# A change to a kernel

A Trainium2 kernel in Tile for eight cores. Each change is traced through the code before it is run; then its result is given, and at the end why.

## The inputs

From the reference program:

~~~python
D_MODEL = 1024
BATCH = 1
SEQ = 256
DEPTH = 2
HEAD_DIM = 64
A_HEADS = 4
A_WIDTH = A_HEADS * HEAD_DIM
B_WIDTH = 256
SHORT_CONV = 3
C_WIDTH = 256
CONF_CONV = 31
D_Q_HEADS = 8
D_KV_HEADS = 2
D_GROUP = D_Q_HEADS // D_KV_HEADS
D_WIDTH = D_Q_HEADS * HEAD_DIM
D_KV_WIDTH = D_KV_HEADS * HEAD_DIM
WINDOW = 128
Q_BLOCK = 128
N_BRANCH = 4
REL_BUCKETS = 32
REL_MAX_DIST = 128
PLE_DIM = 256
D_FF = 2816
EPS = 1e-6
NEG_INF = -1e30
A_QKV_END = 3 * A_WIDTH
A_F_END = A_QKV_END + A_HEADS
B_END = A_F_END + 3 * B_WIDTH
C_END = B_END + 2 * C_WIDTH
D_END = C_END + D_WIDTH + 2 * D_KV_WIDTH
N_IN = D_END + N_BRANCH * D_MODEL
kernel_name = 'hybrid_gated_parallel_mixer'
_drawn_inputs = setup_float32
def setup_float32(seed: int = 0) -> dict:
    key = jax.random.key(0)
    ks = iter(jax.random.split(key, 48))
    def nrm(shape, scale):
        return scale * jax.random.normal(next(ks), shape, jnp.float32)
    def gain(shape):
        return 1.0 + nrm(shape, 0.05)
    D, F = D_MODEL, D_FF
    return {
        'x': nrm((BATCH, SEQ, D), 1.0),
        'p': nrm((DEPTH, BATCH, SEQ, PLE_DIM), 1.0),
        'ffn1_norm_pre': gain((DEPTH, D)),
        'ffn1_w_gu': nrm((DEPTH, D, 2 * F), D ** -0.5),
        'ffn1_w_down': nrm((DEPTH, F, D), F ** -0.5),
        'ffn1_norm_post': gain((DEPTH, D)),
        'mix_norm_pre': gain((DEPTH, D)),
        'w_in': nrm((DEPTH, D, N_IN), D ** -0.5),
        'b_forget': 3.0 + nrm((DEPTH, A_HEADS), 1.0),
        'b_gate': nrm((DEPTH, N_BRANCH * D), 0.1),
        'conv_short': nrm((DEPTH, SHORT_CONV, B_WIDTH), SHORT_CONV ** -0.5),
        'conv_dw': nrm((DEPTH, CONF_CONV, C_WIDTH), CONF_CONV ** -0.5),
        'conv_dw_bias': nrm((DEPTH, C_WIDTH), 0.02),
        'conv_ln_gain': gain((DEPTH, C_WIDTH)),
        'conv_ln_bias': nrm((DEPTH, C_WIDTH), 0.02),
        'attn_sinks': nrm((DEPTH, D_Q_HEADS), 0.5),
        'rel_bias': nrm((REL_BUCKETS, D_Q_HEADS), 0.5),
        'w_br_a': nrm((DEPTH, A_WIDTH, D), A_WIDTH ** -0.5),
        'w_br_b': nrm((DEPTH, B_WIDTH, D), B_WIDTH ** -0.5),
        'w_br_c': nrm((DEPTH, C_WIDTH, D), C_WIDTH ** -0.5),
        'w_br_d': nrm((DEPTH, D_WIDTH, D), D_WIDTH ** -0.5),
        'w_o': nrm((DEPTH, D, D), D ** -0.5),
        'mix_norm_post': gain((DEPTH, D)),
        'ffn2_norm_pre': gain((DEPTH, D)),
        'ffn2_w_gu': nrm((DEPTH, D, 2 * F), D ** -0.5),
        'ffn2_w_down': nrm((DEPTH, F, D), F ** -0.5),
        'ffn2_norm_post': gain((DEPTH, D)),
        'ple_norm_gate': gain((DEPTH, D)),
        'w_ple_gate': nrm((DEPTH, D, D), D ** -0.5),
        'w_ple': nrm((DEPTH, PLE_DIM, D), PLE_DIM ** -0.5),
        'ple_norm_post': gain((DEPTH, D)),
    }
def setup_float32(seed=0):
    import zlib
    import numpy as np
    out = dict(_drawn_inputs(seed))
    spreads = {}
    factors = {'conv_dw_bias': 2.863, 'conv_ln_bias': 6.015, 'attn_sinks': 8.0, 'ple_norm_gate': 6.13}
    for name, (base, spread) in spreads.items():
        noise = np.random.default_rng([zlib.crc32(name.encode()), seed]).standard_normal(out[name].shape)
        drawn = base * np.exp(spread * noise) if base else spread * noise
        out[name] = __import__('jax').numpy.asarray(drawn.astype(out[name].dtype))
    for name, factor in factors.items():
        out[name] = (out[name] * factor).astype(out[name].dtype)
    return out
def setup_inputs():
    return {k: jnp.asarray(v).astype(jnp.bfloat16) for k, v in setup_float32(0).items()}
~~~

## The kernel

This version passes the check below. Parts that the changes do not touch are left out, as marked.

~~~python
import math
import numpy as np
import ml_dtypes
import concourse.bass as bass
from concourse import mybir
BF = mybir.dt.bfloat16
F32 = mybir.dt.float32
I32 = mybir.dt.int32
ALU = mybir.AluOpType
AF = mybir.ActivationFunctionType
AX = mybir.AxisListType
ALL = ("core_a", "core_b", "hbm")
D = 1024
FL = 352
A_F = 768
B0 = 772
C0 = B0 + 768
D0 = C0 + 512
G0 = D0 + 768
EPS = 1e-6
NEG = -1e30
WINDOW = (2.6, 1.6)
SHARE = 0.65
DUTY = 0.6
EXL = (2.1, 1.5)
SPD = 1.0
HOP = 0.15
PR = dict(rn0=-3, rn1=-4, h1=1, gates=0, c=1, a=1, d=0, v=2, b=3, uc=-1, qk=0, fin=-1, down=-1, el=0, proj=-1,
          ple=-3, pp=5, pr=3, lag=0.0, keep=0, gwait=0, stag=3.0)
QK1, QK2, T3, TV, GT, F1 = 0, 128, 256, 384, 512, 1024
WIN_N = 1025
# ... lines 32 to 38 left out
        "w_br_c": (None, None, ALL),
        "w_br_d": (None, None, ALL),
        "attn_sinks": (None, ALL),
        "rel_bias": (None, ALL),
        "conv_short": (None, None, ALL),
        "conv_dw": (None, None, ALL),
        "conv_dw_bias": (None, ALL),
    }
def _consts():
    ident = np.eye(128, dtype=np.float32)
    j = np.arange(128)[:, None]
    kk = np.arange(256)[None, :]
    tri = (j <= kk).astype(np.float32)
    q = np.arange(128)[:, None]
    k = np.arange(128)[None, :]
    mask = np.where(k <= q, 0.0, NEG).astype(np.float32)
    dm = np.tile(np.eye(32, dtype=np.float32), (4, 1))
    oh = np.zeros((128, 384), dtype=np.float32)
    for i in range(383):
        dist = 255 - i
        if 0 <= dist < 128:
            if dist < 16:
                b = dist
            else:
                val = np.float32(np.log(np.float32(dist) / np.float32(16.0))) / np.float32(math.log(128 / 16)) * np.float32(16)
                b = min(16 + int(val), 31)
            oh[b, i] = 1.0
        else:
            oh[32, i] = NEG
    oh[32, 383] = NEG
    cj = ident - np.float32(1.0 / 256)
    sel = np.zeros((128, 128), dtype=np.float32)
    for r in range(32):
        sel[r, (r // 2) * 8 + 6 + r % 2] = 1.0
    return np.concatenate([ident, tri, mask, dm, oh, cj, sel], axis=1).astype(ml_dtypes.bfloat16)
def kernel(tc, ins, outs):
    nc = tc.nc
    V, S, P, T, SP = nc.vector, nc.scalar, nc.gpsimd, nc.tensor, nc.sync
    GROUPS = [list(range(8))]
    out = outs[0]
    from contextlib import ExitStack
    ctx = ExitStack()
    cst = ctx.enter_context(tc.tile_pool(name="cst", bufs=1))
    wp = ctx.enter_context(tc.tile_pool(name="wp", bufs=1))
    ap2 = ctx.enter_context(tc.tile_pool(name="act", bufs=1))
    hp = ctx.enter_context(tc.tile_pool(name="hp", bufs=2))
    sm = ctx.enter_context(tc.tile_pool(name="sm", bufs=4))
    pb = ctx.enter_context(tc.tile_pool(name="pb", bufs=6, space=bass.MemoryType.PSUM))
    pr_ = ctx.enter_context(tc.tile_pool(name="pr", bufs=1, space=bass.MemoryType.PSUM))
    dr = ctx.enter_context(tc.tile_pool(name="dr", bufs=1, space=bass.MemoryType.DRAM))
    blk = tc.block(name="net", schedule_with_timeline_sim=True)
    blk.__enter__()
    pid = SP.partition_id()
    S.preload_act_table_set("natural_log_exp_and_others")
    xs = cst.tile([32, 1024], BF, name="xs")
    for h in range(2):
        SP.dma_start(out=xs[16 * h:16 * h + 16, :], in_=ins["x"][0, bass.ds(pid * 16 + 128 * h, 16), :])
    tab = nc.inline_tensor(_consts(), name="ktab")
    cid = cst.tile([128, 128], BF, name="cid")
    S.dma_start(out=cid[:], in_=tab[:, 0:128])
    grow0 = cst.tile([16, 128], BF, name="grow0")
    S.dma_start(out=grow0[:], in_=ins["ffn1_norm_pre"].rearrange("l (c p) -> (l c) p", p=128))
    ident = cid[:]
    cn = cst.tile([128, 1184], BF, name="cn")
    P.dma_start(out=cn[:, 128:1184], in_=tab[:, 128:1184])
    tri, cmask = cn[:, 128:384], cn[:, 384:512]
    dmask = cn[:, 512:544]
    cJ, selB = cn[:, 928:1056], cn[0:32, 1056:1184]
    wgu, wdn, win, wbr, wo, wpg, wpl = {}, {}, {}, {}, {}, {}, {}
    bulk = []
    clock, arrive = [3.2], {}
    def ld(out, in_, x=1.0):
        d = SP.dma_start(out=out, in_=in_)
        n = 2
        for v in out.shape:
            n *= v
        cost = n * x / 330e3
        acc = 0.0
        if len(bulk) >= 6:
            for prev, c in reversed(bulk):
                acc += c
                if acc >= WINDOW[1 if 0 in win else 0]:
                    tc.add_manual_dep(d.ins, prev.ins.name,
                                      mybir.DependencyInfo(mybir.DependencyClass.Sync, mybir.DependencyReason.DATA),
                                      reason="pace the weight stream")
                    break
        bulk.append((d, cost))
        clock[0] += cost / SHARE
    def load_gu(f, L):
        t = wp.tile([128, 8, 704], BF, name=f"wgu{f}{L}", tag="wgu", bufs=3)
        src = ins[f"ffn{f}_w_gu"][L].rearrange("(k p) n -> p k n", p=128)
        for o, c in ((0, 0), (352, 2816)):
            for q in range(2):
                ld(t[:, 4 * q:4 * q + 4, o:o + 352], src[:, 4 * q:4 * q + 4, bass.ds(pid * FL + c, FL)])
        wgu[f, L] = t
        arrive["gu", f, L] = clock[0]
    def load_dn(f, L):
        t = wp.tile([128, 3, 1024], BF, name=f"wdn{f}{L}", tag="wdn", bufs=3)
        src = ins[f"ffn{f}_w_down"][L]
        ld(t[:, 0, :], src[0:128, :])
        ld(t[:, 1, :], src[128:256, :])
        ld(t[0:96, 2, :], src[256:352, :])
        wdn[f, L] = t
        arrive["dn", f, L] = clock[0]
    def load_win(L):
        t = wp.tile([128, 8, WIN_N], BF, name=f"win{L}", tag="win")
        src = ins["w_in"][L].rearrange("(k p) n -> p k n", p=128)
        def lw(dst, n, off):
            ld(t[:, :, dst:dst + n], src[:, :, bass.ds(off, n)], 2.2)
        lw(T3, 32, pid * 32 + C0)
        lw(T3 + 32, 32, pid * 32 + (C0 + 256))
        lw(T3 + 64, 32, pid * 32 + (B0 + 256))
        lw(T3 + 96, 32, pid * 32 + (B0 + 512))
        lw(QK1, 64, pid * 64 + D0)
        lw(QK1 + 64, 64, (pid // 2) * 64)
        lw(QK2, 64, (pid // 4) * 64 + (D0 + 512))
        lw(QK2 + 64, 64, (pid // 2) * 64 + 256)
        lw(F1, 1, (pid // 2) + A_F)
        lw(TV + 32, 64, (pid // 4) * 64 + (D0 + 640))
        lw(TV + 96, 32, pid * 32 + 512)
        lw(TV, 32, pid * 32 + B0)
        for b in range(4):
            for q in range(2):
                ld(t[:, 4 * q:4 * q + 4, GT + 128 * b:GT + 128 * b + 128],
                   src[:, 4 * q:4 * q + 4, bass.ds(pid * 128 + (G0 + 1024 * b), 128)], 2.0)
        win[L] = t
        arrive["win", L] = clock[0]
    def load_mix(L):
        t = wp.tile([128, 10, 128], BF, name=f"wbr{L}")
        ld(t[:, 0:4, :], ins["w_br_d"][L].rearrange("(q b) n -> q b n", b=4))
        ld(t[:, 4:6, :], ins["w_br_a"][L].rearrange("(q b) n -> q b n", b=2))
        ld(t[:, 6:8, :], ins["w_br_b"][L].rearrange("(q b) n -> q b n", b=2))
        ld(t[:, 8:10, :], ins["w_br_c"][L].rearrange("(q b) n -> q b n", b=2))
        wbr[L] = t
        t = wp.tile([128, 1024], BF, name=f"wo{L}")
        ld(t[:], ins["w_o"][L])
        wo[L] = t
        arrive["wo", L] = clock[0]
    def load_pg(L):
        t = wp.tile([128, 8, 1024], BF, name=f"wpg{L}")
        src = ins["w_ple_gate"][L].rearrange("(k p) n -> p k n", p=128)
        for q in range(8):
            ld(t[:, q:q + 1, :], src[:, q:q + 1, :])
        wpg[L] = t
        arrive["pg", L] = clock[0]
    def load_pl(L):
        t = wp.tile([128, 2, 1024], BF, name=f"wpl{L}")
        src = ins["w_ple"][L].rearrange("(k p) n -> p k n", p=128)
        for q in range(2):
            ld(t[:, q:q + 1, :], src[:, q:q + 1, :])
        wpl[L] = t
        arrive["pl", L] = clock[0]
    PE_, ACT_, DVE_ = 0, 1, 2
    LAG = PR["lag"]
    class Order:
        def __init__(self, banks):
            self.free = [0.0, 0.0, 0.0]
            self.tasks, self.ev, self.seq = [], {}, 0
            self.banks = [0.0] * banks
            self.last = None
        def add(self, gen, t, prio, parent=None):
            task = dict(gen=gen, t=t, prio=prio, req=None, parent=parent, kids=0, seq=self.seq, val=None)
            task["root"] = parent["root"] if parent else task["seq"]
            self.seq += 1
            self.tasks.append(task)
            self.step(task)
        def step(self, task):
            while True:
                try:
                    req = task["gen"].send(task["val"])
                except StopIteration:
                    self.tasks.remove(task)
                    p = task["parent"]
                    if p is not None:
                        p["kids"] -= 1
                        p["t"] = max(p["t"], task["t"])
                        if p["kids"] == 0:
                            p["req"] = ("go",)
                    return
                task["val"] = None
                k = req[0]
                if k == "set":
                    self.ev[req[1]] = task["t"]
                elif k == "prio":
                    task["prio"] += req[1]
                elif k == "lat":
                    task["t"] += req[1]
                elif k == "fork":
                    task["req"] = ("join",)
                    task["kids"] = len(req[1])
                    for g in req[1]:
                        pr = task["prio"]
                        if isinstance(g, tuple):
                            g, pr = g[0], pr + g[1]
                        self.add(g, task["t"], pr, task)
                    return
                elif k == "give":
                    self.banks.append(task["t"])
                else:
                    task["req"] = req
                    return
        def start(self, task):
            r = task["req"]
            if r[0] == "join":
                return None
            if r[0] == "go":
                return task["t"]
            if r[0] == "wait":
                return max(task["t"], self.ev[r[1]]) if r[1] in self.ev else None
            if r[0] == "bank":
                return max(task["t"], sorted(self.banks)[r[1]]) if len(self.banks) > r[1] else None
            t = task["t"]
            if r[0] == PE_ and task.get("pe") == t:
                t -= HOP
            return max(t, self.free[r[0]])
        def warm(self, s0):
            gap = s0 - self.free[PE_]
            ok = [b for b in self.banks if b <= self.free[PE_]]
            n = int(gap * DUTY / 0.135)
            if n < 1 or not ok or self.free[PE_] < 5.0:
                return
            w = pb.tile([128, 512], F32, name="bank")
            for _ in range(n):
                T.matmul(w[:, 0:256], lhsT=ones[:], rhs=wz[:], start=True, stop=True)
            self.banks.remove(max(ok))
            self.banks.append(self.free[PE_] + 0.135 * n + HOP)
        def run(self):
            while self.tasks:
                best = None
                for task in self.tasks:
                    s0 = self.start(task)
                    if s0 is None:
                        continue
                    lag = LAG if task["req"][0] == PE_ and task["prio"] > 0 and self.last != task["root"] else 0.0
                    key = (max(s0, task["t"] + lag), task["prio"], task["t"], task["seq"])
                    if best is None or key < best[0]:
                        best = (key, task)
                assert best is not None, [(k["req"], k["seq"]) for k in self.tasks]
                (s0, _, _, _), task = best
                r = task["req"]
                task["t"] = s0
                if r[0] == "bank":
                    self.banks.remove(min(self.banks))
                    task["val"] = pb.tile([128, 512], F32, name="bank")
                elif r[0] not in ("go", "wait"):
                    if r[0] == PE_:
                        self.last = task["root"]
                        self.warm(s0)
                    self.free[r[0]] = s0 + r[1]
                    task["t"] = s0 + r[1] + HOP
                    task["pe"] = task["t"] if r[0] == PE_ else None
                self.step(task)
    def mm(n, cols=128):
        return (PE_, n * (cols / 1950.0 + 0.002) * SPD)
    def act(n=128, ps=0):
        return (ACT_, 0.10 + n / 1200.0 - 0.05 * ps)
    def dve(n=128):
        return (DVE_, 0.07 + n / 960.0)
    BANK, LBANK, GIVE = ("bank", 0), ("bank", PR["keep"]), ("give",)
    EX = EXL
    ones = cst.tile([128, 128], BF, name="ones")
    V.memset(ones[:], 1.0)
    onesD = cst.tile([128, 128], BF, name="onesD")
    V.memset(onesD[:], 1.0 / 256)
    nJ = cst.tile([128, 128], BF, name="nJ")
    V.memset(nJ[:], -1.0 / 256)
    wz = cst.tile([128, 256], BF, name="wz")
    V.memset(wz[:], 0.0)
    epsb = cst.tile([128, 1], F32, name="epsb")
    V.memset(epsb[:], EPS)
    gt = cst.tile([128, 8, 2, 8], F32, name="gt")
    g0 = cst.tile([128, 16], F32, name="g0")
    upad, sqpad = [], []
    for h in range(2):
        t = cst.tile([128, 8, 32], BF, name=f"upad{h}")
        V.memset(t[:], 0.0)
        upad.append(t)
        t = cst.tile([128, 8, 32], BF, name=f"sqpad{h}")
        V.memset(t[:], 0.0)
        sqpad.append(t)
    x4s, x3s, vps = [], [], {}
    for L in range(2):
        t = cst.tile([128, 288], BF, name=f"x4{L}")
        V.memset(t[:], 0.0)
        x4s.append(t)
        t = cst.tile([96, 264], BF, name=f"x3{L}")
        V.memset(t[:], 0.0)
        x3s.append(t)
        for h in range(2):
            t = cst.tile([128, 2, 128], BF, name=f"vp{L}{h}")
            V.memset(t[:], 0.0)
            vps[L, h] = t
    def gain(i, L):
        if i == 0:
            return g0[:, 8 * L:8 * L + 8].unsqueeze(2).broadcast_to([128, 8, 16])
        return gt[:, i, L, :].unsqueeze(2).broadcast_to([128, 8, 16])
    def bc(r, n=16):
        return r[:].unsqueeze(1).broadcast_to([128, 8, n])
    def ag(h, dst, src, pattern="R p f -> S p R f", sizes=None):
        with tc.collective(replica_groups=GROUPS, shared_outs=[dst], sems=1, stream=f"h{h}") as cc:
            (recv,) = cc.sems
            inc = cc.remote_dma_broadcast_einops(dst, src, remote_sem=recv, repeat=pattern, sizes=sizes)
            cc.wait_inc(recv, inc, acquire=[dst])
    def a2a(h, dst, src):
        with tc.collective(replica_groups=GROUPS, shared_outs=[dst], sems=1, stream=f"h{h}") as cc:
            (recv,) = cc.sems
            inc = cc.remote_dma_broadcast_einops(dst, src, remote_sem=recv, rearrange="R p S f -> S p R f")
            cc.wait_inc(recv, inc, acquire=[dst])
    hs = [None, None]
    def rstd(s, sq, o, n=16):
        yield mm(8, n)
        for c in range(8):
            T.matmul(s[:, o:o + n], lhsT=ones[:], rhs=sq[:, c, :], start=(c == 0), stop=(c == 7))
        l = sm.tile([128, n], F32, name=f"rs_l{n}", bufs=6)
        yield act(n, 1)
        S.activation(l[:], s[:, o:o + n], AF.Ln, scale=1.0 / D, bias=epsb[:])
        r = sm.tile([128, n], F32, name=f"rs_r{n}", bufs=6)
        yield act(n)
        S.activation(r[:], l[:], AF.Exp, scale=-0.5)
        return r
    def pre_norm(h, gi, L, s, o, dst):
        hv = hs[h]
        sq = ap2.tile([128, 8, 16], BF, name=f"sq{h}")
        hg = ap2.tile([128, 8, 16], F32, name=f"hg{h}")
        yield act()
        S.activation(sq[:], hv[:], AF.Square)
        yield dve()
        V.tensor_tensor(hg[:], hv[:], gain(gi, L), ALU.mult)
        r = yield from rstd(s, sq, o)
        yield dve()
        first[h] = V.tensor_tensor(dst, hg[:], bc(r), ALU.mult)
    def gather_u(h, gi, L, s, o):
        u = ap2.tile([128, 8, 16], BF, name=f"u{h}")
        yield from pre_norm(h, gi, L, s, o, u[:])
        U = ap2.tile([128, 8, 8, 16], BF, name=f"U{h}", tag=f"U{h}")
        ag(h, U[:].rearrange("p r c t -> p r (c t)"), u[:].rearrange("p c t -> p (c t)"))
        yield ("set", ("U", h))
        yield ("lat", EX[L])
        return U
    def reduce_post(h, sA, gi, L, f):
        rv = ap2.tile([128, 8, 128], BF, name=f"rv{h}", tag=f"rv{h}")
# ... lines 380 to 385 left out
        sq = ap2.tile([128, 8, 16], BF, name=f"sq{h}")
        yield act(128, 1)
        S.activation(sq[:], fv, AF.Square)
        fg = ap2.tile([128, 8, 16], F32, name=f"hg{h}")
# ... lines 390 to 392 left out
        t = ap2.tile([128, 8, 16], F32, name=f"pt{h}")
        yield dve()
        V.tensor_tensor(t[:], fg[:], bc(r), ALU.mult)
        hn = hp.tile([128, 8, 16], F32, name=f"h{h}")
# ... lines 397 to 399 left out
    def norm_gather(h, sA, g1, g2, L):
        yield ("prio", RN[h])
        yield from reduce_post(h, sA, g1, L, fb[h])
        U = yield from gather_u(h, g2, L, fb[h], 160)
        yield ("prio", -RN[h])
        return U
    def out_proj(h, lhs, rhs, nk, last=None, res=None):
        sA = ap2.tile([128, 8, 8, 16], BF, name=f"sA{h}", tag=f"sA{h}")
        if res is not None:
            res.append(sA)
        uid[0] += 1
        u = uid[0]
        bk = {}
        def mmul(c0, m, ks):
            for k in ks:
                T.matmul(bk[c0][:, 128 * (m - c0):128 * (m - c0) + 128], lhsT=lhs(m, k), rhs=rhs(k),
                         start=(k == 0), stop=(k == nk - 1))
        def pe():
            groups = ((0, 4), (4, 6), (6, 8))
            early = set()
            if last is not None:
                for c0, c1 in groups:
                    if c0 == 6:
                        bk[c0] = fb[h]
                    else:
                        bk[c0] = yield BANK
                    yield mm(nk - 1)
                    mmul(c0, c0, range(nk - 1))
                yield ("wait", last)
            for c0, c1 in groups:
                if last is None:
                    if c0 == 6:
                        bk[c0] = fb[h]
                    else:
                        bk[c0] = yield BANK
                for m in range(c0, c1):
                    ks = range(nk - 1, nk) if last is not None and m == c0 else range(nk)
                    yield mm(len(ks))
                    mmul(c0, m, ks)
                yield ("set", (u, c0))
        left = {0: 1, 4: 1, 6: 2}
        def evac(b, c0, c1, eng):
            yield ("wait", (u, b))
            src = bk[b][:, 128 * (c0 - b):128 * (c1 - b)].rearrange("p (c s t) -> p s c t", c=c1 - c0, s=8)
            yield act(128 * (c1 - c0)) if eng is S else dve(128 * (c1 - c0))
            (S.copy if eng is S else V.tensor_copy)(sA[:, :, c0:c1, :], src)
            left[b] -= 1
            if left[b] == 0 and b != 6:
                yield GIVE
# ... lines 449 to 451 left out
    RN = (PR["rn0"], PR["rn1"])
    def ffn(h, U, f, L):
        wg, wd = wgu[f, L], wdn[f, L]
        hid = ap2.tile([128, 3, 128], BF, name=f"hid{h}")
# ... lines 456 to 458 left out
        def pe():
            yield ("wait", ("gu", f, L))
            for o, ms in ((0, (0, 1)), (0, (2,)), (352, (0, 1)), (352, (2,))):
                if (o, ms[0]) == (0, 2):
                    b = fb[h]
                else:
                    b = yield BANK
                bk[o, ms[0]] = b
                for m in ms:
                    n = 128 if m < 2 else 96
                    c = 128 * (m - ms[0])
                    for k in range(8):
                        if k % 4 == 0:
                            yield mm(4)
                        T.matmul(b[0:n, c:c + 128], lhsT=wg[:, k, o + 128 * m:o + 128 * m + n],
                                 rhs=U[:, :, k, :], start=(k == 0), stop=(k == 7))
                yield ("set", (u, o, ms[0]))
        def el(m, w):
            n = 128 if m < 2 else 96
            e = ap2.tile([128, w], F32, name=f"fe{h}{m}")
            t = ap2.tile([128, w], F32, name=f"ft{h}{m}")
            yield ("wait", (u, 0, m))
            g = bk[0, m][0:n, 0:w]
            yield act(w, 1)
            S.activation(e[0:n, :], g, AF.Exp, scale=-1.0)
            yield act(w)
            S.activation(e[0:n, :], e[0:n, :], AF.Ln, bias=1.0)
            yield act(w)
            S.activation(e[0:n, :], e[0:n, :], AF.Exp, scale=-1.0)
            yield dve(w)
            V.tensor_tensor(t[0:n, :], e[0:n, :], g, ALU.mult)
            if m == 0:
                yield GIVE
            yield ("wait", (u, 352, m))
            yield dve(w)
            V.tensor_tensor(hid[0:n, :, :].rearrange("p m t -> p (m t)")[:, 128 * m:128 * m + w], t[0:n, :],
                            bk[352, m][0:n, 0:w], ALU.mult)
            yield GIVE
            yield ("set", (u, "hid", m))
        kk = (128, 128, 96)
        def down():
            yield ("wait", (u, "hid", 0))
            yield ("wait", ("dn", f, L))
            return (yield from out_proj(h, lambda m, k: wd[0:kk[k], k, 128 * m:128 * m + 128],
                                        lambda k: hid[0:kk[k], k, :], 3, (u, "hid", 2), res))
        res = []
        yield ("fork", [pe(), (el(0, 256), PR["el"]), (el(2, 128), PR["el"]), (down(), PR["down"])])
        return res[0]
    grow = cst.tile([128, 128], BF, name="grow")
    srow = cst.tile([32, 128], BF, name="srow")
    V.memset(srow[:], 0.0)
    lng = cst.tile([128, 2, 2, 2], BF, name="lng")
    r4 = cst.tile([1, 4], BF, name="r4")
    rel = cst.tile([33, 1], BF, name="rel")
    V.memset(rel[32:33, :], 1.0)
    ps_ = cst.tile([32, 2, 256], BF, name="ps_")
    oh = cst.tile([33, 384], BF, name="oh")
    def small_loads_sp():
        for L in range(2):
            SP.dma_start(out=srow[4 * L:4 * L + 4, :],
                         in_=ins["b_gate"][L, :].rearrange("(b n) -> b n", b=4)[:, bass.ds(pid * 128, 128)])
        SP.dma_start(out=r4[:, 2:4], in_=ins["b_forget"].rearrange("l h -> h l")[bass.ds(pid // 2, 1), :])
        for L in range(2):
            for h in range(2):
                SP.dma_start(out=ps_[16 * h:16 * h + 16, L, :], in_=ins["p"][L, 0, bass.ds(pid * 16 + 128 * h, 16), :])
    gnames = ["ffn1_norm_pre", "ffn1_norm_post", "mix_norm_pre", "mix_norm_post",
              "ffn2_norm_pre", "ffn2_norm_post", "ple_norm_gate", "ple_norm_post"]
    small = [(grow[16 * i:16 * i + 16, :], ins[gnames[i]].rearrange("l (c p) -> (l c) p", p=128)) for i in (1, 2)]
    for L in range(2):
        small.append((srow[8 + 8 * L:8 + 8 * L + 7, :].rearrange("g (j c) -> g j c", j=4),
                      ins["conv_dw"][L, 0:28, :].rearrange("(g j) c -> g j c", j=4)))
        small.append((srow[8 + 8 * L + 7:8 + 8 * L + 8, 0:96].rearrange("g (j c) -> g j c", j=3),
                      ins["conv_dw"][L, 28:31, :].rearrange("(g j) c -> g j c", j=3)))
    NPRE = len(small)
    small += [(grow[16 * i:16 * i + 16, :], ins[gnames[i]].rearrange("l (c p) -> (l c) p", p=128))
              for i in (0, 3, 4, 5, 6, 7)]
    for L in range(2):
        small.append((srow[24 + L:25 + L, 0:96].rearrange("g (j c) -> g j c", j=3), ins["conv_short"][L:L + 1, :, :]))
    small.append((srow[26:28, 0:32], ins["conv_dw_bias"][:, :]))
    small.append((r4[:, 0:2], ins["attn_sinks"].rearrange("l o -> o l")))
    small.append((lng[:, 0], ins["conv_ln_gain"].rearrange("l (q b) -> q l b", b=2)))
    small.append((lng[:, 1], ins["conv_ln_bias"].rearrange("l (q b) -> q l b", b=2)))
    def small_loads(a, b, after=None):
        for o, i in small[a:b]:
            d = P.dma_start(out=o, in_=i)
            if after is not None:
                tc.add_manual_dep(d.ins, after.ins.name,
                                  mybir.DependencyInfo(mybir.DependencyClass.Sync, mybir.DependencyReason.DATA),
                                  reason="behind the first exchange")
    st = cst.tile([128, 32], F32, name="st")
    cdw, csh, bm = [], [], []
    lnn = cst.tile([128, 2, 2, 2], F32, name="lnn")
    lnp = cst.tile([128, 2, 2, 2], F32, name="lnp")
    sc4 = cst.tile([128, 4], F32, name="sc4")
    pT = cst.tile([128, 2, 2, 32], BF, name="pT")
    pn = [None, None]
    def prep_gains():
        b = yield BANK
        yield mm(1)
        T.matmul(b[:, 0:128], lhsT=grow[:], rhs=ident, start=True, stop=True)
        gv = gt[:].rearrange("p n l c -> p n (l c)")
        ptv = b[:, 0:128].rearrange("p (n m) -> p n m", n=8)
        yield dve()
        V.tensor_copy(gv, ptv)
        for i in (1, 5):
            yield dve(16)
            V.tensor_scalar(gv[:, i:i + 1], ptv[:, i:i + 1], 0.5, None, ALU.mult)
        yield GIVE
    def prep_mix():
        b = yield BANK
        yield mm(1)
        T.matmul(b[:, 0:32], lhsT=srow[:], rhs=cid[0:32, 0:32], start=True, stop=True)
        yield dve(32)
        V.tensor_copy(st[:], b[:, 0:32])
        yield dve(8)
        V.tensor_scalar(st[:, 0:8], b[:, 0:8], -1.0, None, ALU.mult)
        yield mm(1)
        T.matmul(b[:, 32:36], lhsT=ones[0:1, :], rhs=r4[:], start=True, stop=True)
        yield dve(8)
        V.tensor_copy(sc4[:], b[:, 32:36])
        yield GIVE
        for L in range(2):
            t = cst.tile([128, 8, 32], BF, name=f"cdw{L}")
            yield dve(256)
            V.tensor_tensor(t[:], dmask.unsqueeze(1).broadcast_to([128, 8, 32]),
                            st[:, 8 + 8 * L:16 + 8 * L].unsqueeze(2).broadcast_to([128, 8, 32]), ALU.mult)
            cdw.append(t)
            t = cst.tile([96, 32], BF, name=f"csh{L}")
            yield dve(32)
            V.tensor_scalar(t[:], cn[0:96, 512:544], st[0:96, 24 + L:25 + L], None, ALU.mult)
            csh.append(t)
        yield dve(8)
        V.tensor_scalar(lnn[:], lng[:], -1.0, None, ALU.mult)
        yield dve(8)
        V.tensor_copy(lnp[:], lng[:])
        yield ("set", "prepc")
        for L in range(2):
            t = cst.tile([128, 257], BF, name=f"bm{L}")
# ... lines 597 to 599 left out
            V.tensor_copy(t[:, 256:257], sc4[:, L:L + 1])
            bm.append(t)
        yield ("set", "prep")
    def prep_p():
        b = yield BANK
        yield mm(4, 32)
        for L in range(2):
            for k in range(2):
                o = 32 * (2 * L + k)
                T.matmul(b[:, o:o + 32], lhsT=ps_[:, L, 128 * k:128 * k + 128], rhs=cid[0:32, 0:32], start=True, stop=True)
        yield dve()
        V.tensor_copy(pT[:].rearrange("p l k t -> p (l k t)"), b[:, 0:128])
        yield GIVE
        yield ("set", "pT")
    def ple_proj(L):
# ... lines 615 to 623 left out
        sq = ap2.tile([128, 8, 32], BF, name="sqp")
        yield act(256)
        S.activation(sq[:], bv, AF.Square)
        pg = ap2.tile([128, 8, 32], F32, name="pgp")
# ... lines 628 to 630 left out
        t = cst.tile([128, 8, 32], F32, name=f"pn{L}")
# ... lines 632 to 637 left out
    GO = (0, 1, 3, 2)
    def mixer(h, U, L):
        w = win[L]
        x4, x3 = x4s[L], x3s[L]
        K = (h, L)
# ... lines 643 to 646 left out
        uc = ap2.tile([128, 8, 128], BF, name=f"uc{h}", tag=f"rv{h}")
        kT = ap2.tile([128, 128], BF, name=f"kT{h}")
        qT = ap2.tile([128, 128], BF, name=f"qT{h}")
        lh = ap2.tile([128, 2, 128], BF, name=f"lh{h}")
        vp = vps[L, h]
        kTs[h], lhs_[h] = kT, lh
        gth = ap2.tile([128, 4, 128], BF, name=f"gth{h}")
        Yc = ap2.tile([128, 2, 128], BF, name=f"Yc{h}")
        Yd = ap2.tile([128, 8, 128], BF, name=f"Yd{h}")
        yc2 = ap2.tile([128, 2, 128], BF, name=f"yc2{h}")
        yps_, fz_ = {}, {}
        def proj(b, o, c0, m):
            for k in range(8):
                T.matmul(b[0:m, o:o + 128], lhsT=w[:, k, c0:c0 + m], rhs=U[:, :, k, :], start=(k == 0), stop=(k == 7))
# ... lines 661 to 680 left out
        def ucopy():
            yield dve(128)
            V.tensor_copy(uc[:, 0:4, :].rearrange("p c (r t) -> p c r t", r=8), U[:, :, 0:4, :].rearrange("p r c t -> p c r t"))
            yield dve(128)
            V.tensor_copy(uc[:, 4:8, :].rearrange("p c (r t) -> p c r t", r=8), U[:, :, 4:8, :].rearrange("p r c t -> p c r t"))
            yield ("set", ("uc", K))
        def gates():
            yield ("wait", (("V", "D", "A")[PR["gwait"]], K))
            gb = yield LBANK
            e = ap2.tile([128, 512], F32, name=f"ge{h}")
# ... lines 691 to 708 left out
        def br_c():
# ... lines 710 to 713 left out
            eb = ap2.tile([32, 128], F32, name=f"eb{h}")
# ... lines 715 to 732 left out
            yc = ap2.tile([32, 128], BF, name=f"yc{h}")
# ... lines 734 to 738 left out
            for s in range(2):
                T.matmul(cb[:, 128 * s:128 * s + 128], lhsT=cJ,
                         rhs=Yc[:, s, :], start=True, stop=False)
                T.matmul(cb[:, 128 * s:128 * s + 128], lhsT=nJ[:], rhs=Yc[:, 1 - s, :], start=False, stop=True)
            sqc = ap2.tile([128, 2, 128], BF, name=f"sqc{h}")
            yield act(256, 1)
# ... lines 745 to 748 left out
            rb = ap2.tile([128, 128], F32, name=f"rb{h}")
# ... lines 750 to 754 left out
            def half(i):
                xc = ap2.tile([128, 128], F32, name=f"xc{h}{i}")
                yield dve()
                V.scalar_tensor_tensor(xc[:], cb[:, 128 * i:128 * i + 128], lnp[:, 0, L, i:i + 1], rb[:], ALU.mult, ALU.mult)
                ec = ap2.tile([128, 128], F32, name=f"ec{h}{i}")
# ... lines 760 to 768 left out
        def br_b():
# ... lines 770 to 773 left out
            cgs = ap2.tile([32, 128], F32, name=f"cgs{h}")
# ... lines 775 to 783 left out
            bgs = ap2.tile([32, 128], F32, name=f"bgs{h}")
# ... lines 785 to 790 left out
            yield mm(1)
            T.matmul(yps[0:32, 128:256], lhsT=csh[L][:], rhs=x3[:, 128 * h:128 * h + 128], start=True, stop=True)
            ybt = ap2.tile([32, 128], BF, name=f"ybt{h}")
            yield dve()
            V.tensor_tensor(ybt[:], yps[0:32, 128:256], bgs[:], ALU.mult)
            yield mm(1)
            T.matmul(yps[:, 0:128], lhsT=selB, rhs=ybt[:], start=True, stop=False)
            yield ("set", ("B", K))
        def qk():
            yield ("wait", ("K", K))
            yield act(128, 1)
            S.activation(qT[:], qb[:, 0:128], AF.Copy, scale=0.125)
            yield act(128, 1)
            S.copy(kT[:], qb[:, 128:256])
            yield GIVE
            yield ("set", ("qk", K))
        def vv():
            yield ("wait", ("F", K))
            nz = sm.tile([128, 1], F32, name="lf_z")
# ... lines 810 to 812 left out
            zm = sm.tile([128, 1], F32, name="lf_m")
            yield dve(8)
            V.scalar_tensor_tensor(zm[:], nz[:], -1.0, nz[:], ALU.mult, ALU.min)
            e = sm.tile([128, 1], F32, name="lf_e")
            yield act(8)
            S.activation(e[:], zm[:], AF.Exp)
            y = sm.tile([128, 1], F32, name="lf_y")
            yield act(8)
            S.activation(y[:], e[:], AF.Ln, bias=1.0)
            nlf = sm.tile([128, 1], F32, name="lf_n")
# ... lines 823 to 829 left out
        def vcopy():
            yield ("wait", ("V", K))
            vf = ap2.tile([128, 128], BF, name=f"vf{h}")
            yield dve()
            V.tensor_copy(vf[:], vb[:, 0:128])
            yield mm(1)
            T.matmul(vb[:, 128:256], lhsT=vf[:], rhs=ident, start=True, stop=True)
            v8 = vp[:].rearrange("k x (p e) -> k x p e", e=8)
            yield dve(64)
# ... lines 839 to 842 left out
        def head(br):
            yield ("wait", ("qk", K))
            yield ("wait", "prep" if br == "d" else ("lh", K))
            s = yield BANK
            x = 0 if br == "d" else 1
            if br == "d":
                n = nk + 1
                yield mm(3 * (h + 1))
                T.matmul(s[:, 0:n], lhsT=ident, rhs=bm[L][:, 256 - nk:257], start=True, stop=False)
            else:
                n = nk
                yield mm(5 * (h + 1))
# ... lines 855 to 862 left out
            mx = sm.tile([128, 1], F32, name="mx")
            yield dve(n)
            V.tensor_reduce(mx[:], s[:, 0:n], AX.X, ALU.max, negate=True)
            pr = ap2.tile([128, 257], BF, name=f"pr{br}{h}")
            ssum = sm.tile([128, 1], F32, name="ssum")
            yield (ACT_, 0.25 + n / 1100.0)
            S.activation(pr[:, 0:n], s[:, 0:n], AF.Exp, bias=mx[:], accum_out=ssum[:])
            ri = sm.tile([128, 1], F32, name="ri")
            yield dve(8)
            V.reciprocal(ri[:], ssum[:])
            dg = ap2.tile([128, 128], BF, name=f"dg{br}{h}")
# ... lines 874 to 876 left out
            for j in range(h + 1):
                T.matmul(s[:, 128 * j:128 * j + 128], lhsT=pr[:, 128 * j:128 * j + 128], rhs=dg[:], start=True, stop=True)
            pts = ap2.tile([128, 256], BF, name=f"pts{br}{h}")
            if br == "d":
                yield act(nk, 1)
                S.copy(pts[:, 0:nk], s[:, 0:nk])
            else:
                yield dve(nk)
                V.tensor_copy(pts[:, 0:nk], s[:, 0:nk])
            yield GIVE
            yield ("wait", ("vp", K))
            yield ("wait", ("B", K) if br == "d" else ("D", K))
            yield mm(h + 1)
            for j in range(h + 1):
                T.matmul(yps_[0][:, 0:128], lhsT=vps[L, j][:, x, :], rhs=pts[:, 128 * j:128 * j + 128],
                         start=False, stop=(br == "a" and j == h))
            yield ("set", ("D", K) if br == "d" else ("A", K))
        def attn():
            yield ("fork", [(head("d"), PR["d"]), (head("a"), PR["a"])])
            yT = ap2.tile([128, 128], BF, name=f"yT{h}")
            yield dve()
            V.tensor_copy(yT[:], yps_[0][:, 0:128])
            ag(h, Yd[:], yT[:], "R (p b) t -> S (R p) b t", dict(b=8))
            yield ("lat", EX[L])
            yield ("set", ("Yd", K))
        def free_qv():
            yield ("wait", ("xb", K))
            yield ("wait", ("glu", K))
            yield GIVE
            for k in ("vp", "lh", "B"):
                yield ("wait", (k, K))
            yield GIVE
        m4 = ap2.tile([128, 4, 128], BF, name=f"m4{h}")
        m1 = ap2.tile([128, 128], BF, name=f"m1{h}")
        bbs = {}
        wb = wbr[L]
        def fin():
# ... lines 914 to 916 left out
            for o, lst in ((0, (4, 5)), (128, (6, 7)), (256, (0, 1, 2, 3))):
                yield mm(len(lst))
                for i, b in enumerate(lst):
                    T.matmul(bb[:, o:o + 128], lhsT=wb[:, b, :], rhs=Yd[:, b, :], start=(i == 0), stop=(i == len(lst) - 1))
            yield ("wait", ("gth", K))
            yield dve(384)
# ... lines 923 to 928 left out
        def gates2():
            yield from gates()
            yield ("set", ("gth", K))
# ... lines 932 to 945 left out
    def ple(h, L, f):
        up, sq = upad[h], sqpad[h]
        hv = hs[h]
        negr = sm.tile([128, 1], F32, name="ple_n")
        b = yield BANK
        def stats():
# ... lines 952 to 958 left out
            l = sm.tile([128, 1], F32, name="ple_l")
            yield act(8)
            S.activation(l[:], f[:, 200:201], AF.Ln, scale=1.0 / D, bias=epsb[:])
            r = sm.tile([128, 1], F32, name="ple_r")
# ... lines 963 to 966 left out
        def gate():
            yield dve()
            V.tensor_tensor(up[:, :, 0:16], hv[:], gain(6, L), ALU.mult)
            yield ("wait", ("pg", L))
            yield mm(8, 256)
            for j in range(4):
                for k in range(8):
                    T.matmul(b[32 * j:32 * j + 32, 0:256], lhsT=up[:, k, :], rhs=wpg[L][:, k, 256 * j:256 * j + 256],
                             start=(k == 0), stop=(k == 7), tile_position=(0, 32 * j))
        yield ("fork", [gate(), stats()])
        tg = ap2.tile([128, 256], BF, name=f"tg{h}")
        pe = ap2.tile([128, 256], F32, name=f"pe{h}")
        yield act(256, 1)
        S.activation(pe[:], b[:, 0:256], AF.Exp, scale=negr[:])
        yield act(256)
        S.activation(pe[:], pe[:], AF.Ln, bias=1.0)
        yield act(256)
        S.activation(tg[:], pe[:], AF.Exp, scale=-1.0)
        yield mm(2)
        for e in range(2):
            T.matmul(b[:, 256 + 128 * e:384 + 128 * e], lhsT=tg[:, 128 * e:128 * e + 128], rhs=ident, start=True, stop=True)
        t = ap2.tile([128, 8, 16], F32, name=f"pt{h}")
        tv = b[:, 256:512].rearrange("p (e j t) -> p e j t", e=2, j=4)
        yield ("wait", f"pn{L}")
        for e in range(2):
            yield dve(64)
            V.tensor_tensor(t[:].rearrange("p (j e) t -> p e j t", e=2)[:, e], tv[:, e, :, 0:16],
                            pn[L][:, :, 16 * h:16 * h + 16].rearrange("p (j e) t -> p e j t", e=2)[:, e], ALU.mult)
        yield GIVE
        hn = hp.tile([128, 8, 16], F32, name=f"h{h}")
        yield dve()
        V.tensor_tensor(hn[:], hs[h][:], t[:], ALU.add)
        hs[h] = hn
    ident = cid[:]
    first = {}
    def stream(h):
        for L in range(2):
            yield ("prio", RN[h])
            U = yield from gather_u(h, 0, L, fb[h], 0)
            yield ("prio", -RN[h])
            sA = yield from ffn(h, U, 1, L)
            U = yield from norm_gather(h, sA, 1, 2, L)
            sA = yield from mixer(h, U, L)
            U = yield from norm_gather(h, sA, 3, 4, L)
            sA = yield from ffn(h, U, 2, L)
            yield ("prio", PR["ple"])
            yield from reduce_post(h, sA, 5, L, fb[h])
            yield from ple(h, L, fb[h])
            yield ("prio", -PR["ple"])
        hb = ap2.tile([128, 8, 16], BF, name=f"hb{h}")
        yield dve()
        V.tensor_copy(hb[:], hs[h][:])
        ob = [None, None]
        ob[0] = yield BANK
        ob[1] = yield BANK
        yield mm(8)
        for c in range(8):
            T.matmul(ob[c // 4][0:16, 128 * (c % 4):128 * (c % 4) + 128], lhsT=hb[:, c, :], rhs=ident, start=True, stop=True)
        ot = ap2.tile([16, 1024], BF, name=f"ot{h}", tag=f"sA{h}")
        yield act(512)
        S.copy(ot[:, 0:512], ob[0][0:16, :])
        yield dve(512)
        V.tensor_copy(ot[:, 512:1024], ob[1][0:16, :])
        yield GIVE
        yield GIVE
        O = ap2.tile([128, 1024], BF, name=f"O{h}", tag=f"U{h}")
        ag(h, O[:], ot[:], "R t f -> S (R t) f")
        SP.dma_start(out=out[0, 128 * h:128 * h + 128, :], in_=O[:])
    def prep():
        yield ("wait", ("U", 1))
        small_loads(NPRE, len(small), first[1])
        yield ("lat", 7.0)
        yield from prep_gains()
        yield ("lat", 2.0)
        yield from prep_mix()
        yield from prep_p()
    def loads():
        load_win(0)
        SP.dma_start(out=base[:], in_=scr[127:127 + 128 * 383].rearrange("(q i) -> q i", i=383)[:, 0:256])
        load_mix(0)
        load_gu(2, 0)
        load_dn(2, 0)
        load_pl(0)
        load_pg(0)
        load_gu(1, 1)
        load_dn(1, 1)
        load_win(1)
        load_mix(1)
        load_gu(2, 1)
        load_dn(2, 1)
        load_pl(1)
        load_pg(1)
    relb = cst.tile([33, 128], BF, name="relb")
    tz = cst.tile([128, 384], BF, name="tz")
    base = cst.tile([128, 256], BF, name="bmb")
    scr = dr.tile([128 * 384], BF, name="scr")
    S.dma_start(out=rel[0:32, :], in_=ins["rel_bias"][:, :])
    S.dma_start(out=oh[:], in_=tab[0:33, 544:928])
    load_gu(1, 0)
    load_dn(1, 0)
    small_loads_sp()
    ms = tc.manual_schedule(engines={mybir.EngineType.PE, mybir.EngineType.Activation, mybir.EngineType.DVE})
    ms.__enter__()
    order = Order(6)
    fb = [pr_.tile([128, 512], F32, name=f"fb{h}") for h in range(2)]
    xp = fb[0]
    wu = pb.tile([128, 512], F32, name="bank")
    for _ in range(10):
        T.matmul(wu[:, 0:256], lhsT=ones[:], rhs=wz[:], start=True, stop=True)
    tzp = pb.tile([128, 512], F32, name="bank")
    V.tensor_copy(relb[:], rel[:].broadcast_to([33, 128]))
    T.matmul(xp[:, 256:272], lhsT=grow0[:], rhs=cid[0:16, 0:16], start=True, stop=True)
    V.tensor_copy(g0[:], xp[:, 256:272])
    for c in range(8):
        T.matmul(xp[:, 32 * c:32 * c + 32], lhsT=xs[:, 128 * c:128 * c + 128], rhs=cid[0:32, 0:32], start=True, stop=True)
    for h in range(2):
        t = hp.tile([128, 8, 16], F32, name=f"h{h}")
        V.tensor_copy(t[:], xp[:, 0:256].rearrange("p (c x) -> p c x", c=8)[:, :, 16 * h:16 * h + 16])
        hs[h] = t
    T.matmul(tzp[:, 0:384], lhsT=relb[:], rhs=oh[:], start=True, stop=True)
    V.tensor_copy(tz[:], tzp[:, 0:384])
    SP.dma_start(out=scr[:].rearrange("(q i) -> q i", i=384), in_=tz[:])
    loads()
    small_loads(0, NPRE)
    order.ev.update(arrive)
    order.add(stream(0), 4.0, 0)
    order.add(stream(1), 4.0 + PR["stag"], PR["h1"])
    order.add(prep(), 0.0, PR["pr"])
    order.add(ple_proj(0), 0.0, PR["pp"])
    order.add(ple_proj(1), 0.0, PR["pp"])
    order.run()
    ms.__exit__(None, None, None)
    blk.__exit__(None, None, None)
    ctx.close()
~~~

## The check

Each version is built for the chip and then run in the instruction-level simulator with its race detector on. The run must end, and the outputs must be finite and agree with the reference within bounds. A version can fail by a data race, a semaphore race, a deadlock, NaN or inf, wrong values, a read of memory that it has not written, or a refusal by the build. The simulator fills memory that was never written with NaN and refuses most reads of bytes that still belong to an earlier tile. Tile gives a tile its slot at its first write; tiles of one tag take their slots in the order in which the code first writes them, while other ready work may be reordered; a deadlock over slots is found when the kernel is built.

## Change 1, to the kernel above

~~~diff
--- before.py
+++ after.py
@@ -100,7 +100,6 @@
     S.dma_start(out=grow0[:], in_=ins["ffn1_norm_pre"].rearrange("l (c p) -> (l c) p", p=128))
     ident = cid[:]
     cn = cst.tile([128, 1184], BF, name="cn")
-    P.dma_start(out=cn[:, 128:1184], in_=tab[:, 128:1184])
     tri, cmask = cn[:, 128:384], cn[:, 384:512]
     dmask = cn[:, 512:544]
     cJ, selB = cn[:, 928:1056], cn[0:32, 1056:1184]
@@ -114,7 +113,7 @@
             n *= v
         cost = n * x / 330e3
         acc = 0.0
-        if len(bulk) >= 6:
+        if len(bulk) >= 4:
             for prev, c in reversed(bulk):
                 acc += c
                 if acc >= WINDOW[1 if 0 in win else 0]:
@@ -254,7 +253,7 @@
         def warm(self, s0):
             gap = s0 - self.free[PE_]
             ok = [b for b in self.banks if b <= self.free[PE_]]
-            n = int(gap * DUTY / 0.135)
+            n = int(gap * (DUTY if s0 > 12 else 1.1) / 0.135)
             if n < 1 or not ok or self.free[PE_] < 5.0:
                 return
             w = pb.tile([128, 512], F32, name="bank")
@@ -529,7 +528,8 @@
                       ins["conv_dw"][L, 0:28, :].rearrange("(g j) c -> g j c", j=4)))
         small.append((srow[8 + 8 * L + 7:8 + 8 * L + 8, 0:96].rearrange("g (j c) -> g j c", j=3),
                       ins["conv_dw"][L, 28:31, :].rearrange("(g j) c -> g j c", j=3)))
-    NPRE = len(small)
+    small.append((cn[:, 128:1184], tab[:, 128:1184]))
+    NPRE = 0
     small += [(grow[16 * i:16 * i + 16, :], ins[gnames[i]].rearrange("l (c p) -> (l c) p", p=128))
               for i in (0, 3, 4, 5, 6, 7)]
     for L in range(2):
@@ -1033,6 +1033,11 @@
         ag(h, O[:], ot[:], "R t f -> S (R t) f")
         SP.dma_start(out=out[0, 128 * h:128 * h + 128, :], in_=O[:])
     def prep():
+        yield ("wait", ("U", 0))
+        yield mm(3)
+        T.matmul(tzp[:, 0:384], lhsT=relb[:], rhs=oh[:], start=True, stop=True)
+        yield dve(384)
+        V.tensor_copy(tz[:], tzp[:, 0:384])
         yield ("wait", ("U", 1))
         small_loads(NPRE, len(small), first[1])
         yield ("lat", 7.0)
@@ -1042,8 +1047,9 @@
         yield from prep_p()
     def loads():
         load_win(0)
+        SP.dma_start(out=scr[:].rearrange("(q i) -> q i", i=384), in_=tz[:])
+        load_mix(0)
         SP.dma_start(out=base[:], in_=scr[127:127 + 128 * 383].rearrange("(q i) -> q i", i=383)[:, 0:256])
-        load_mix(0)
         load_gu(2, 0)
         load_dn(2, 0)
         load_pl(0)
@@ -1071,7 +1077,7 @@
     fb = [pr_.tile([128, 512], F32, name=f"fb{h}") for h in range(2)]
     xp = fb[0]
     wu = pb.tile([128, 512], F32, name="bank")
-    for _ in range(10):
+    for _ in range(14):
         T.matmul(wu[:, 0:256], lhsT=ones[:], rhs=wz[:], start=True, stop=True)
     tzp = pb.tile([128, 512], F32, name="bank")
     V.tensor_copy(relb[:], rel[:].broadcast_to([33, 128]))
@@ -1083,11 +1089,7 @@
         t = hp.tile([128, 8, 16], F32, name=f"h{h}")
         V.tensor_copy(t[:], xp[:, 0:256].rearrange("p (c x) -> p c x", c=8)[:, :, 16 * h:16 * h + 16])
         hs[h] = t
-    T.matmul(tzp[:, 0:384], lhsT=relb[:], rhs=oh[:], start=True, stop=True)
-    V.tensor_copy(tz[:], tzp[:, 0:384])
-    SP.dma_start(out=scr[:].rearrange("(q i) -> q i", i=384), in_=tz[:])
     loads()
-    small_loads(0, NPRE)
     order.ev.update(arrive)
     order.add(stream(0), 4.0, 0)
     order.add(stream(1), 4.0 + PR["stag"], PR["h1"])
~~~

### Trace

1. The hunks in order.
   - (a) The Pool DMA that fills `cn[:, 128:1184]` leaves the top of the kernel.
   - (b) In `ld`, the pacing threshold `len(bulk) >= 6` becomes 4.
   - (c) `warm` uses factor 1.1 in place of `DUTY` = 0.6 when `s0 <= 12`. It touches scratch tiles of tag `bank` in pool `pb`, 6 slots.
   - (d) The `cn` load joins `small`, and `NPRE` becomes 0.
   - (e) `prep()` gains a wait on `("U", 0)`, the matmul into `tzp[:, 0:384]` and the copy into `tz`.
   - (f) `loads()` gains the DMA `scr <- tz` after `load_win(0)`, and `base <- scr` moves behind `load_mix(0)`.
   - (g) The warm-up matmuls on `wu` go from 10 to 14.
   - (h) The straight-line matmul, copy, `scr` DMA and `small_loads(0, NPRE)` leave the end of the setup.

2. Hunk (b). The first `ld` with five entries in `bulk` may now carry a manual dependency; before, seven were needed. The edge runs from a new SP DMA to one traced earlier on SP. With `load_gu(1, 0)` giving 4 entries and `load_dn(1, 0)` 3, the fifth `ld` walks backwards. Each gate/up piece costs 2·128·4·352/330e3 = 1.09, so two pieces reach 2.18 and three reach 3.28 against `WINDOW[0]` = 2.6. The edge lands on the third entry back. It always points backwards in trace order and so forms no cycle with the other dependencies alone.

3. Hunks (c) and (g). `wu` receives 14 whole overwrites with `start=True`, reading `ones` and `wz`, both set by `V.memset` above. More trips add no slot. In `warm`, for a gap of 1.0, n goes from 4 to 8. The tile is still one `bank`, written and never read. Its slot can be released after its own matmuls, and `self.banks` keeps its length through the remove and append pair. Nothing here depends on a later instruction.

4. Hunks (a) and (d): does any reader of `cn` come before the new write in trace order? The views `tri`, `cmask`, `dmask`, `cJ`, `selB` are only access patterns. The setup matmuls read `cid`, `ones`, `wz`, `grow0`, `xs`, and the matmul moved into `prep` reads `relb`, `oh`; none of them reads `cn`. `oh[:]` is the separate tile loaded by `S.dma_start(out=oh[:], in_=tab[0:33, 544:928])`. Inside `order.run()`, `prep` calls `small_loads(NPRE, len(small), first[1])` once `("U", 1)` is set. `prep_mix`, which reads `dmask`, comes after it in the same generator. `br_c` and `br_b` belong to `mixer`, which follows a whole ffn and a `norm_gather` in the stream. In the model stream 1 starts at 7.0, and its `("U", 1)` comes after one short norm. Stream 0 must first finish 48 matmul groups and their evacuation after its 2.1 lag. The load should be traced first, though `reduce_post` and `head` are partly left out.

5. Hunk (d), indices. Before, `small[0:NPRE]` held two `grow` pieces and four `srow` pieces. With `NPRE = 0`, the call in `prep` covers `small[0:len]`, so all of these plus `cn` are issued there. The readers `prep_gains` (`grow`) and `prep_mix` (`srow`) are traced after that. `V.memset(srow[:], 0.0)` is traced earlier than the DMAs, so the zero fill does not overwrite them. `first[1]` exists because `pre_norm(1, ...)` assigns it before `("U", 1)` is set. The DMA on the Pool queue casts nothing, as `tab` and `cn` are both bfloat16. No operand fault follows.

6. Hunk (e), the bank. `tzp` is created by `pb.tile` in the setup but first written in `prep`, and `Order(6)` does not count it. Could its matmul meet six held slots and wait for a PE instruction behind it? `("U", 0)` is set when the first gather is traced, and stream 0 then takes `("lat", EX[L])` = 2.1 before its first `BANK`. `wu` and any warm tiles need only their own matmuls to finish. `prep` runs at the time of `("U", 0)` with negligible competition. The opening lines of `ple_proj` are left out, so its count is not known. A deadlock is not shown by the printed lines.

7. Hunk (e), operands. `relb` is written by `V.tensor_copy(relb[:], rel[:].broadcast_to([33, 128]))`, which stays in the setup. `oh` is loaded beforehand. The output of 384 fp32 columns is 1536 bytes, within one 2 KiB bank. The copy into bf16 `tz` is SBUF output from PSUM input, which VectorE may do. The pair is legal in itself.

8. Hunks (f) and (h): who writes `tz` before its first read? The removed straight-line `V.tensor_copy(tz[:], tzp[:, 0:384])` stood before the removed DMA. Now the only writer is the copy in the generator `prep`. `loads()` is an ordinary function, called once, directly before `order.ev.update(arrive)`. Its second action after `load_win(0)` is `SP.dma_start(out=scr[:]..., in_=tz[:])`.

9. The calls by hand, in the order Python makes them: `fb`, `wu`, `tzp` created; `relb` copied; `g0`, `hs` set; `loads()` traces 20 window pieces, then `scr <- tz`, then four `wbr` pieces and `wo`, then `base <- scr`, then the rest. Next come `order.add(stream(0), ...)` and `order.add(stream(1), ...)`. `order.add(prep(), ...)` runs the generator only to its first yield, `("wait", ("U", 0))`. Only within `order.run()` does it pass `yield mm(3)` and trace the matmul, then `yield dve(384)` and trace the copy into `tz`.

10. Could dependency tracking still put the copy first? Dependencies follow the order in which accesses are traced. The DMA reads `tz` with no earlier write, so it gets no read-after-write edge to the copy. The copy, traced later, is a write after that read and must wait for the DMA instead. The order is therefore fixed the wrong way round on every schedule. `("wait", ...)` in `Order` is only a Python model and emits no semaphore. No memset covers `tz`: the list of memsets is `ones`, `onesD`, `nJ`, `wz`, `epsb`, `upad`, `sqpad`, `x4`, `x3`, `vp`, `srow`, `rel[32:33]`.

11. Consequence. `tz` has no first write before its first read, so that read meets a tile with no contents: 128 x 384 elements never written. Left to run, NaN would pass through `scr` to `base` and probably on to the bias tiles `bm`, whose deciding lines are left out. The read itself comes earlier than any such NaN.

12. Moving `base <- scr` behind `load_mix(0)` keeps it after `scr <- tz` in trace order. That DRAM pair has its write before its read, and it closes.

13. Weighing. The pacing, warm-up and `cn` moves close. The `tzp` slot is a small unproved risk. The `scr` DMA in `loads()` reading `tz` ahead of its only writer is certain on every schedule and is met first, near the window loads. The forecast is a failure by reading memory never written; NaN in the attention bias would be the later face of the same fault.

Verdict before the run: it reads memory that it has not written, or goes out of bounds (chance of passing: 3 in 100).

### Result

The version read memory that it had not written, or went out of bounds.

~~~text
concourse.bass_interp.WorkerFailure: Worker process crashed during simulation: 1 (exit code 1), 2 (exit code 1), 3 (exit code 1), 4 (exit code 1), 5 (exit code 1), 6 (exit code 1), 7 (exit code 1), 8 (exit code 1)
Worker 1 raised RuntimeError: Attempt to read data for sbuf tensor tz_180 (id: 42) accessed memory that's uninitialized
(The other workers' errors are in this exception's `raised`, and on stderr.)
~~~

## Trying a fix

Steps 8 to 10 already found this. The `tz` that worker 1 names as sbuf tensor `tz_180` (id 42) is read by `scr <- tz`, traced in `loads()` before its only writer in `prep`; all eight workers crashed. The repair traces `scr <- tz` and `base <- scr` directly after that copy, keeping the deferred matmul.

~~~diff
--- before.py
+++ after.py
@@ -1039,4 +1039,6 @@
         yield dve(384)
         V.tensor_copy(tz[:], tzp[:, 0:384])
+        P.dma_start(out=scr[:].rearrange("(q i) -> q i", i=384), in_=tz[:])
+        P.dma_start(out=base[:], in_=scr[127:127 + 128 * 383].rearrange("(q i) -> q i", i=383)[:, 0:256])
         yield ("wait", ("U", 1))
         small_loads(NPRE, len(small), first[1])
@@ -1048,7 +1050,5 @@
     def loads():
         load_win(0)
-        SP.dma_start(out=scr[:].rearrange("(q i) -> q i", i=384), in_=tz[:])
         load_mix(0)
-        SP.dma_start(out=base[:], in_=scr[127:127 + 128 * 383].rearrange("(q i) -> q i", i=383)[:, 0:256])
         load_gu(2, 0)
         load_dn(2, 0)
~~~

The trace now runs matmul, copy, `scr`, `base`, and later `prep_mix`, where the left-out readers of `base` likely stand. Each read therefore follows its write. Using `P` keeps both transfers off the SP queue, where `load_win(1)` must wait for the single `win` slot. What remains is the uncounted `tzp` bank, the late `cn` load and left-out readers; early bank use is light, so a pass is likely. Chance of passing: 84 in 100.

The patched version passed the check.

The run confirms the repaired order and that the uncounted `tzp` slot builds; it was not run on a chip. The patch cures the fault: `scr <- tz` and then `base <- scr` follow the only writer. It gives up the places of hunk (f) around `load_mix(0)` on the SP queue, and uses Pool instead. That SP would have failed was not tested. That the readers of `base` stand in `prep_mix` was guessed from left-out lines.

## Why change 1 failed

The deciding rule comes from the code and from how Tile tracks accesses: a dependency follows the order in which Python traces the accesses, so a read traced before any write has no writer to wait for. In the passing kernel straight-line order before `loads()` protected the pair.

A chip (not run) would copy whatever bytes `tz` held into `scr` and `base`, and likely into `bm`, whose building lines are partly left out.

The trace in hindsight. The forecast was right, and steps 8 to 10 decided it. These two statements are false. Step 2: "The first `ld` with five entries in `bulk`" and "before, seven were needed"; the test `len(bulk) >= 4` passes with four entries, on the fifth `ld`, and the old one with six, on the seventh. Step 4: "48 matmul groups"; the gate/up part of `ffn` has 6 groups of 8, which is 48 matmuls. Neither touches the finding. Step 6 left the `tzp` slot open, resting partly on the left-out opening of `ple_proj`; the patched version keeps that late `tzp` write and builds, so no slot deadlock arises there. Step 11 said only probably for the path into `bm`, and no run shows it.

To carry over. When a write is moved into a generator that runs later, list everything traced before that write, in plain function calls and in other generators, and check that none of it is a read that needs the moved write.
